# A change to a kernel

A Trainium2 kernel in Tile. Each change is traced through the code before it is run; then its result is given, and at the end why.

## The inputs

From the reference program:

~~~python
D_MODEL = 1024
BATCH = 1
SEQ = 256
DEPTH = 2
HEAD_DIM = 64
NSA_HEADS = 8
NSA_KV_HEADS = 2
NSA_GROUP = NSA_HEADS // NSA_KV_HEADS
MOBA_HEADS = 8
MIX_WIDTH = (NSA_HEADS + MOBA_HEADS) * HEAD_DIM
ROT_DIM = HEAD_DIM // 4
ROPE_THETA = 500000.0
CMP_LEN = 32
CMP_STRIDE = 16
CMP_HIDDEN = 256
SLC_BLOCK = 64
SLC_TOPN = 16
WINDOW = 512
MOBA_BLOCK = 256
MOBA_TOPK = 3
Q_BLOCK = 128
SLC_CHUNK = 128
MOBA_CHUNK = 32
D_FF = 2816
EPS = 1e-6
NEG = -1e30
FORCE_BONUS = 1e4
NSA_Q_COLS = NSA_HEADS * HEAD_DIM
NSA_KV_COLS = 3 * 2 * NSA_KV_HEADS * HEAD_DIM
NSA_GATE_COLS = NSA_HEADS * 3
MOBA_COLS = 3 * MOBA_HEADS * HEAD_DIM
IN_COLS = NSA_Q_COLS + NSA_KV_COLS + NSA_GATE_COLS + MOBA_COLS
RW_HEADS = 8
RW_HEAD_DIM = 64
RW_WIDTH = RW_HEADS * RW_HEAD_DIM
RW_DECAY_RANK = 64
RW_ICLR_RANK = 64
RW_GATE_RANK = 128
RW_COLS = 3 * RW_WIDTH + RW_DECAY_RANK + RW_ICLR_RANK + RW_GATE_RANK
RW_GN_EPS = 64e-5
RET_HEADS = 4
RET_QK_DIM = 64
RET_V_DIM = 128
RET_CHUNK = 128
def setup_inputs(seed=0):
    out = dict(first_inputs(seed))
    for name, value in second_inputs(seed + 1).items():
        if name != "x":
            out[name + "_2"] = value
    return out
def setup_inputs(seed=0):
    import zlib
    import numpy as np
    out = dict(_drawn_inputs(seed))
    spreads = {}
    factors = {'norm_ffn1': 3.579,
     'norm_mix': 4.318,
     'pos_ck': 8.0,
     'norm_ffn2': 4.128,
     'rw_w_up_2': 8.0,
     'rw_a0_2': 6.018,
     'rw_k_k_2': 4.867,
     'rw_k_a_2': 4.236,
     'rw_lnx_g_2': 5.402,
     'rw_lnx_b_2': 8.0,
     'sg_ln_g_2': 6.443,
     'sg_ln_b_2': 23.897,
     'ffn_conv_b_2': 4.942,
     'sg_b_2': 3.03}
    for name, (base, spread) in spreads.items():
        noise = np.random.default_rng([zlib.crc32(name.encode()), seed]).standard_normal(out[name].shape)
        drawn = base * np.exp(spread * noise) if base else spread * noise
        out[name] = __import__('jax').numpy.asarray(drawn.astype(out[name].dtype))
    for name, factor in factors.items():
        out[name] = (out[name] * factor).astype(out[name].dtype)
    return out
~~~

## The kernel

This version passes the check below. Parts that the changes do not touch are left out, as marked.

~~~python
import math
from contextlib import ExitStack
import numpy as np
import concourse.bass as bass
import concourse.tile as tile
from concourse import mybir
F32 = mybir.dt.float32
F32R = mybir.dt.float32r
BF16 = mybir.dt.bfloat16
U32 = mybir.dt.uint32
AF = mybir.ActivationFunctionType
ALU = mybir.AluOpType
AX = mybir.AxisListType
P = 128
D = 1024
S = 256
NT = 2
# ... lines 18 to 26 left out
def constants():
    f = np.float32
    c = {}
    i = np.arange(P)
    c["ident"] = np.eye(P)
    c["cmask"] = np.concatenate([np.zeros((P, P)), np.where(i[None, :] > i[:, None], NEG, 0.0)], 1)
    n = np.arange(16)
    t = np.arange(S).reshape(NT, P)
    ok = (16 * n[None, None] + 31 <= t[:, :, None]) & (n < 15)
    c["cneg"] = np.where(ok, 0.0, NEG).transpose(1, 0, 2).reshape(P, -1)
    c["c01"] = ok.astype(f).transpose(1, 0, 2).reshape(P, -1)
    c["bmask"] = (i[:, None] // 16 == np.arange(8)[None]).astype(f)
    def rope(inv):
        ang = np.arange(S, dtype=f)[:, None] * inv[None].astype(f)
        co, si = np.cos(ang), np.sin(ang)
        full = np.concatenate([co, co, -si, si], 1)
        return full.reshape(NT, P, -1).transpose(1, 0, 2).reshape(P, -1)
    c["rope1"] = rope(np.power(f(500000.0), -(np.arange(0, 16, 2, dtype=f) / f(16))))
    c["rope2"] = rope(f(1.0) / np.power(f(10000.0), np.linspace(0.0, 1.0, 32, dtype=f)))
    lg = np.log(1.0 - 2.0 ** (-5.0 - np.arange(4)))
    diff = i[None, :] - i[:, None]
    dec = np.where(diff[:, None] >= 0, np.exp(np.maximum(diff, 0)[:, None] * lg[None, :, None]), 0.0)
    c["rdec"] = (0.125 * dec).reshape(P, -1)
    c["rkdec"] = 0.125 * np.exp((127.0 - i)[:, None] * lg[None])
    qd = np.exp((i + 1.0)[None] * lg[:, None])
    c["rqdec"] = np.stack([np.repeat(qd[2 * a : 2 * a + 2], 64, axis=0) for a in range(2)], 1).reshape(P, -1)
    c["tri"] = -EM05 * ((i[:, None] <= i[None]).astype(f) - (i[:, None] <= 63))
    c["fcol"] = -EM05 * np.stack([i >= 64, i <= 63], 1)
    incl = (i[:, None] <= i[None]).astype(f)
# ... lines 56 to 61 stand in the diff
        o += v.shape[1]
        cols.append(v.astype(f))
    return np.ascontiguousarray(np.concatenate(cols, 1)), off
CST, COFF = constants()
UNIT = np.zeros((P, 16, 32), np.float32)
for _c in range(16):
    UNIT[:64, _c, _c] = 1.0
    UNIT[64:, _c, _c + 16] = 1.0
def lay_out(inputs):
    a = {k: np.asarray(v) for k, v in inputs.items()}
    out = {}
    out["cst"] = CST
    out["unit"] = UNIT.reshape(P, 512)
    out["x"] = a["x"].reshape(S, D)
    gs = [a[n][l].reshape(KD, P).T for n in NORMS for l in range(DEPTH)]
    out["gains"] = np.concatenate(gs, 1)
    out["pos"] = np.concatenate(
        [a[n][l].reshape(16, P).T for l in range(DEPTH) for n in ("pos_ck", "pos_cv")], 1
    )
    conv = np.concatenate([a["ffn_conv_w_2"], a["ffn_conv_b_2"][:, None]], 1)
# ... lines 82 to 84 left out
    out["rows"] = np.concatenate(
# ... lines 86 to 91 left out
    return {k: np.ascontiguousarray(v) for k, v in out.items()}
class Meter:
    def __init__(self):
        self.t = dict.fromkeys(("PE", "DVE", "ACT", "POOL", "SP"), 0.0)
        self.data, self.used, self.slot, self.cut, self.rings, self.last, self.func = {}, {}, {}, {}, {}, 0.0, None
# ... lines 97 to 101 left out
    def key(self, ap):
        name = ap.tensor.name
        div = self.cut.get(name)
        return name if div is None else (name, ap.offset // div % 2)
    def of(self, aps):
        return max((self.data.get(self.key(a), 0.0) for a in aps), default=0.0)
    def add(self, eng, op, args, kw):
        aps = [a for a in list(args) + list(kw.values()) if hasattr(a, "tensor") and hasattr(a, "free_size")]
        out = [a for a in (args[0] if args else kw.get("out"), kw.get("accum_out")) if a is not None]
        ins = [a for a in aps if all(a is not o for o in out)]
        start = max([self.t[eng]] + [self.data.get(self.key(a), 0.0) + 0.1 for a in ins]
                    + [self.slot.get(a.tensor.name, 0.0) for a in out])
        n = out[0].free_size()
        if op == "dma_start":
            self.t[eng] = start + (1.0 if eng == "POOL" else 0.05)
# ... lines 117 to 124 stand in the diff
                cost = (0.02 if op == "copy" else 0.06) + n * 0.00092
                func = args[2] if len(args) > 2 else None
                if func not in (None, AF.Copy, AF.Identity, AF.Square, self.func):
                    if (self.func, func) not in ((AF.Tanh, AF.Sigmoid), (AF.Sigmoid, AF.Tanh)):
                        cost += 1.3
                    self.func = func
            elif ALU.pow in args:
                cost = 0.3 + 0.16 * n
            else:
                cost = 0.04 + n * (0.0009 if op == "memset" else 0.0023)
            end = start + cost
            self.t[eng] = end
        for a in aps:
            name = a.tensor.name
            self.used[name] = max(self.used.get(name, 0.0), end)
        for a in out:
            k = self.key(a)
            self.data[k] = max(self.data.get(k, 0.0), end)
        if eng != "PE":
            self.last = max(self.last, end)
class Metered:
    def __init__(self, engine, name, meter):
        self.engine, self.name, self.meter = engine, name, meter
    def __getattr__(self, op):
        f = getattr(self.engine, op)
        def call(*args, **kw):
            self.meter.add(self.name, op, args, kw)
            return f(*args, **kw)
# ... lines 153 to 166 left out
NRAW, NSPLIT, AHEAD, PACE = 5, 6, 3, 1.0
class Builder:
    def __init__(self, tc, ctx, A, out):
        self.tc, self.A, self.out = tc, A, out
        self.meter = Meter()
        nc = self.nc = Engines(tc.nc, self.meter)
        self.cp = ctx.enter_context(tc.tile_pool(name="cp", bufs=1))
        self.wp = ctx.enter_context(tc.tile_pool(name="wp", bufs=NRAW))
        self.up = ctx.enter_context(tc.tile_pool(name="up", bufs=5))
# ... lines 176 to 182 left out
    def constants(self):
        nc, A = self.nc, self.A
# ... lines 185 to 187 left out
        self.ident = self.cp.tile([P, P], F32, name="ident")
# ... lines 189 to 192 left out
        for b in range(2):
            c = slice(b * 512, (b + 1) * 512)
            nc.sync.dma_start(self.x[0][:, c], A["x"][0:P, c])
            if b == 0:
                nc.scalar.dma_start(self.ident, A["cst"][:, 0:P])
                nc.scalar.dma_start(self.gains, A["gains"])
        nc.sync.dma_start(self.x[1], A["x"][P:2 * P])
        nc.vector.memset(self.mh, -0.5)
        nc.scalar.copy(self.small("warm", 8, 1), self.mh)
        nc.gpsimd.memset(self.dbd, 0.0)
        def rest():
            yield lambda: self.take_next >= 4
            nc.scalar.dma_start(self.cst, A["cst"][:, P:])
        self.begin(rest(), 0)
    def begin(self, gen, rank=0):
        self.tasks.append(Task(gen, rank))
        self.tasks.sort(key=lambda x: x.rank)
    def step(self, task):
        self.meter.last = self.meter.t["PE"]
# ... lines 212 to 216 left out
        if y is None:
            task.ready = self.meter.last + 0.1
        elif callable(y):
# ... lines 220 to 252 left out
    def c(self, name):
        o, n = COFF[name]
        return self.cst[:, o - P:o - P + n]
    def u(self, name, dt=F32, n=512):
        t = self.up.tile([P, n], dt, tag="u", bufs=NUNIT, name=name)
        return t
    def ps(self, name, tag="px"):
        bufs = 4 if tag == "px" else 2
        t = self.pp.tile([P, 512], F32, tag=tag, bufs=bufs, name=name)
        self.meter.new(t, tag, bufs)
        return t
    def small(self, name, n, bufs=4):
        return self.sp.tile([P, n], F32, tag=f"{name}", bufs=bufs, name=name)
# ... lines 266 to 271 left out
    def fetch(self, freed, pace=BIG):
        nc = self.nc
        while True:
            did = False
            if self.dma_next < len(self.plan) and self.dma_next < self.split_next + NRAW:
                ap, k, n = self.plan[self.dma_next]
                raw = self.wp.tile([P, 1024], F32, tag="raw", bufs=NRAW, name="raw")
# ... lines 279 to 285 left out
            if (i < self.dma_next and i < self.take_next + AHEAD and i < freed + NSPLIT
                    and max(m["DVE"], m["ACT"]) < m["PE"] + pace):
                _, k, n = self.plan[i]
                m = k * n
                raw = self.raws.pop(i)
                h = self.wp.tile([P, 1024], F32R, tag="wh", bufs=NSPLIT, name="wh")
                lo = self.wp.tile([P, 1024], F32R, tag="wl", bufs=NSPLIT, name="wl")
# ... lines 293 to 326 left out
    def proj(self, xT, kn, n, evac, tag="ps", head=False):
        ps = [self.ps(f"pj{t}", tag) for t in range(NT)]
        per = max(1, 1024 // n)
        first = min(NSPLIT - 1, kn // per) if head else 1
# ... lines 331 to 333 left out
        while k0 < kn:
# ... lines 335 to 351 left out
            k0, first = k, 1
    def accum(self, hT, kn, after, scale=1.0, tail=NSPLIT - 1):
# ... lines 354 to 358 left out
                acc[t] = [self.ps(f"acc{t}{b}", ("ps", "pq")[t]) for b in range(2)]
# ... lines 360 to 395 left out
    def mean_sq(self, t):
        ss = self.small("ss", 2)
        for b in range(2):
            yield from self.have(t, b)
            self.nc.scalar.activation(self.u("junk", BF16), self.half(t, b), AF.Square, scale=1.0 / 32,
                                      accum_out=ss[:, b:b + 1])
        v, r = self.small("xv", 1), self.small("xr", 1, 6)
        self.nc.gpsimd.tensor_scalar(v, ss[:, 0:1], ss[:, 1:2], EPS, ALU.add, ALU.add)
# ... lines 404 to 412 left out
    def norm(self, t, gi, scaled=False):
        nc = self.nc
        F = "p (k f) -> p k f"
        diag = self.ident
        if scaled:
            r = yield from self.mean_sq(t)
            yield
            diag = self.u("diag", F32, P)
            nc.vector.tensor_scalar(diag, self.ident, r, None, ALU.mult)
            yield
        xg = []
        for i in range(2):
            yield from self.have(t, i)
            pt = self.ps("pt")
            for k in range(4):
                c = slice(k * P, (k + 1) * P)
                if scaled:
                    nc.tensor.matmul(pt[:, c], self.half(t, i)[:, c], diag, start=True, stop=True)
                else:
                    nc.tensor.transpose(pt[:, c], self.half(t, i)[:, c], diag)
            g = self.gains[:, gi * KD + i * 4:gi * KD + i * 4 + 4, None].to_broadcast([P, 4, P])
            xg.append(self.u("xg").rearrange(F, f=P))
            nc.vector.tensor_tensor(xg[i], pt.rearrange(F, f=P), g, ALU.mult)
            nc.scalar.copy(self.xh[:, i * 4:i * 4 + 4, t], xg[i])
        for i in range(2):
            c = slice(i * 4, i * 4 + 4)
            nc.vector.tensor_tensor(self.xl[:, c, t], xg[i], self.xh[:, c, t].bitcast(F32), ALU.subtract)
        self.ready_xT[t] = True
        if not scaled:
            yield
            self.rstd[t] = yield from self.mean_sq(t)
# ... lines 444 to 446 left out
    def turned(self, name, src, m=512):
        pt = self.ps("pt")
        for k in range(m // P):
            self.nc.tensor.transpose(pt[:, k * P:(k + 1) * P], src[:, k * P:(k + 1) * P], self.ident)
        h, lo = self.u(name + "h", F32R), self.u(name + "l", F32R)
        self.nc.scalar.copy(h[:, :m], pt[:, :m])
        yield
        self.nc.vector.tensor_tensor(lo[:, :m], pt[:, :m], h[:, :m].bitcast(F32), ALU.subtract)
        v = "p (k f) -> p k f"
        return h.rearrange(v, f=P), lo.rearrange(v, f=P)
# ... lines 457 to 461 left out
    def ffn(self, after):
        nc = self.nc
        hT = {}
        def turn(h, s, t, n):
            yield [h]
            hT[s // 512, t] = yield from self.turned("hT", h, n)
        for s in range(0, DFF, 512):
# ... lines 469 to 473 left out
            def up(t, p):
                h = self.u("h")
                nc.vector.scalar_tensor_tensor(h[:, :n], p[:, :n], self.rstd[t], sg[t][:, :n], ALU.mult, ALU.mult)
                self.begin(turn(h, s, t, n))
            self.proj(self.xT, KD, n, gate, "ps", s == 0)
            self.proj(self.xT, KD, n, up, "pq")
        def get(k, t):
            self.need(lambda: (k // 4, t) in hT)
            h, lo = hT[k // 4, t]
            return h[:, k % 4], lo[:, k % 4]
        self.accum(get, DFF // P, after, 0.5)
    def residual(self, t, b, acc, scale=1.0):
        xv = self.half(t, b)
        if scale == 1.0:
            self.nc.vector.tensor_tensor(xv, acc, xv, ALU.add)
        else:
            self.nc.vector.scalar_tensor_tensor(xv, acc, scale, xv, ALU.mult, ALU.add)
        self.halves[t] = b + 1
    def rope(self, v, t, name, nh, dim):
# ... lines 493 to 495 left out
        def tab(o, n):
            return r[:, None, o:o + n].to_broadcast([P, nh, n])
        a = self.u("ropa")[:, :nh * dim].rearrange("p (h d) -> p h d", d=dim)
        b = self.u("ropb")[:, :nh * dim].rearrange("p (h d) -> p h d", d=dim)
        nc.vector.tensor_tensor(a, v[:, :, :dim], tab(0, dim), ALU.mult)
        nc.vector.tensor_tensor(b[:, :, :half], v[:, :, half:dim], tab(dim, half), ALU.mult)
        nc.vector.tensor_tensor(b[:, :, half:], v[:, :, :half], tab(dim + half, half), ALU.mult)
        nc.vector.tensor_tensor(v[:, :, :dim], a, b, ALU.add)
    def transpose4(self, name, src):
        pt = self.ps("pt")
        for k in range(4):
            self.nc.tensor.transpose(pt[:, k * P:(k + 1) * P], src[:, k * P:(k + 1) * P], self.ident)
# ... lines 508 to 542 stand in the diff
                    mn = self.small("mn", 2, 6)
                    for e in range(2):
                        c = slice(e * w, (e + 1) * w)
                        nc.vector.tensor_tensor_reduce(sm[:, c], ps[:, c], mask, op0=ALU.add, op1=ALU.min, scale=-0.125,
# ... lines 547 to 562 stand in the diff
            self.proj_plan(self.A["w_in"][l], 0, KD, c0, n)
        self.accum_plan(self.A["w_out"][l], 0, KD)
    def mixer1(self, l, after):
        nc, A = self.nc, self.A
        H64 = "p (h d) -> p h d"
        def group(name, n=512, m=None, then=None):
            r = []
            def evac(t, ps):
                r.append(self.u(name))
                nc.scalar.activation(r[t][:, :m or n], ps[:, :m or n], AF.Copy, scale=self.rstd[t])
                if then is not None:
# ... lines 574 to 597 stand in the diff
                yield [cds[t]]
# ... lines 599 to 675 stand in the diff
            self.rope(km[t].rearrange(H64, d=64), t, "rope1", 8, 16)
        qm = group("qm")
        for t in range(NT):
            self.rope(qm[t].rearrange(H64, d=64), t, "rope1", 8, 16)
        vm = group("vm")
        qmT, kmT = [], []
        def moba():
            yield lambda: (0, 1) in oT
            for t in range(NT):
# ... lines 685 to 719 stand in the diff
            h, lo = oT[k // 4, t]
# ... lines 721 to 728 stand in the diff
            self.wc.append(c)
    def compress(self, l, cT, kc_out, vc_out):
        nc, A = self.nc, self.A
        wk = self.u("wk")[:, :256].rearrange("p (a z d) -> p a z d", a=2, z=2)
        wv = self.u("wv")[:, :128].rearrange("p (a d) -> p a d", a=2)
# ... lines 734 to 761 stand in the diff
        for a in range(2):
            nc.tensor.matmul(pk[:, 0:32], wk[:, a].rearrange("p z d -> p (z d)"), hid[0][:, a], start=a == 0, stop=a == 1)
        for a in range(2):
            nc.tensor.matmul(pk[:, 64:128], hid[1][:, a], wv[:, a], start=a == 0, stop=a == 1)
        kc = self.u("kc")[:, :64].rearrange("p (g z n) -> p g z n", g=2, z=2)
        nc.gpsimd.memset(kc, 0.0)
        for z in range(2):
            nc.vector.tensor_copy(kc[z * 64:(z + 1) * 64, :, z], pk[z * 64:(z + 1) * 64, 0:32].rearrange("p (g n) -> p g n", g=2))
        vc = self.u("vc")
        nc.vector.tensor_tensor(vc.rearrange("p (h d) -> p h d", d=64), pk[:, None, 64:128].to_broadcast([P, 8, 64]),
                                self.c("bmask")[:, :, None].to_broadcast([P, 8, 64]), ALU.mult)
# ... lines 773 to 782 stand in the diff
                nc.tensor.matmul(sc[:, p * 32:(p + 1) * 32], qT[t][:, p], kc[0][:, p // 2].rearrange("p z n -> p (z n)"),
                                 start=True, stop=True)
            s = self.u("cs")[:, :P].rearrange(HN, n=16)
            neg = self.c("cneg")[:, None, t * 16:(t + 1) * 16].to_broadcast([P, 8, 16])
            one = self.c("c01")[:, None, t * 16:(t + 1) * 16].to_broadcast([P, 8, 16])
            nc.vector.scalar_tensor_tensor(s, sc[:, :P].rearrange(HN, n=16), 0.125, neg, ALU.mult, ALU.add)
            m = self.small("cm", 16, 2)
            nc.vector.tensor_reduce(m[:, :8], s, AX.X, ALU.max)
            nc.vector.tensor_tensor(s, s, m[:, :8, None].to_broadcast([P, 8, 16]), ALU.subtract)
            e = self.u("ce")
            ev = e[:, :P].rearrange(HN, n=16)
            nc.scalar.activation(ev, s, AF.Exp)
# ... lines 795 to 804 stand in the diff
            pt = self.ps("pt")
            nc.tensor.transpose(pt[:, :P], es[t][:, :P], self.ident)
            eT = self.u("eT")
            nc.scalar.copy(eT[:, :P], pt[:, :P])
# ... lines 809 to 818 stand in the diff
        yield
        for b in range(2):
            xv = self.half(t, b)
            self.nc.vector.scalar_tensor_tensor(xv, xv, r, g[b], ALU.mult, ALU.mult)
    def gain_row(self, name):
        g = [self.u("grow") for _ in range(2)]
        for b in range(2):
            self.nc.sync.dma_start(g[b], self.bcast(self.A[name][b * 512:(b + 1) * 512], 512))
        return g
    def conv_plan(self, l):
        w = self.A["ffn_w_up_2"][l]
        for f0 in range(0, DFF // P, 2):
# ... lines 831 to 833 left out
        self.accum_plan(self.A["ffn_w_down_2"][l], 0, DFF // P)
    def conv_ffn(self, l, after):
        nc, A = self.nc, self.A
        cv = self.u("conv")[:, :176].rearrange("p (k j) -> p k j", j=4)
        nc.sync.dma_start(cv, A["conv"][l].rearrange("p (k j) -> p k j", j=4))
        nk = DFF // P
        hT = {}
        for f0 in range(0, nk, 2):
            tags = ("ps", "pq") if f0 % 4 else ("px", "px")
            ps = {(half, f): self.ps("cf", tags[half]) for half in range(2) for f in range(2)}
            for k0 in (0, 4):
                for half in range(2):
# ... lines 846 to 848 left out
                    for f in range(2):
                        c = slice(f * P, (f + 1) * P)
                        for k in range(4):
                            self.mm3(ps[half, f][:, :S], wh[:, k, c], wl[:, k, c],
# ... lines 853 to 857 left out
            for f in range(2):
                self.begin(self.conv_gate(f0 + f, [ps[half, f] for half in range(2)], cv, hT))
        def get(k, t):
            self.need(lambda: k in hT)
            return [hT[k][:, o + t * P:o + (t + 1) * P] for o in (0, S)]
        self.accum(get, nk, after)
    def conv_gate(self, k, ps, cv, hT):
        nc = self.nc
        cs = self.u("cs")
        for half in range(2):
            pr = cv[:, half * (DFF // P) + k]
            o, c = ps[half][:, :S], cs[:, half * S:(half + 1) * S]
            nc.scalar.activation(c, o, AF.Identity, scale=pr[:, 2:3], bias=pr[:, 3:4])
        yield
        for half in range(2):
            pr = cv[:, half * (DFF // P) + k]
            o, c = ps[half][:, :S], cs[:, half * S:(half + 1) * S]
            nc.vector.scalar_tensor_tensor(c[:, 1:], o[:, :-1], pr[:, 1:2], c[:, 1:], ALU.mult, ALU.add)
            nc.vector.scalar_tensor_tensor(c[:, 2:], o[:, :-2], pr[:, 0:1], c[:, 2:], ALU.mult, ALU.add)
        yield
        nc.scalar.activation(cs[:, :S], cs[:, :S], AF.Silu)
        yield
        nc.vector.tensor_tensor(cs[:, :S], cs[:, :S], cs[:, S:], ALU.mult)
        h = self.u("h", F32R)
        nc.scalar.copy(h[:, :S], cs[:, :S])
        yield
        nc.vector.tensor_tensor(h[:, S:], cs[:, :S], h[:, :S].bitcast(F32), ALU.subtract)
        hT[k] = h
    def scaled(self, name, ps, t, n=512, func=AF.Copy):
# ... lines 887 to 889 left out
    def mixer2_plan(self, l):
        w_in, w_b = self.A["w_in_2"][l], self.A["w_branch_2"][l]
        def cols(c0, n=512):
            self.proj_plan(w_in, 0, KD, c0, n)
        def branch(b):
            for hf in range(2):
                self.proj_plan(w_b[b], 0, 4, hf * 512, 512)
# ... lines 897 to 903 left out
        self.accum_plan(self.A["w_out_2"][l], 0, KD)
    def shifted_mix(self, l, st, name, c0, n, eng):
# ... lines 906 to 916 left out
        def mix():
            for t in range(NT):
                yield [prev[t]]
                eng.tensor_tensor(prev[t][:, :n], prev[t][:, :n], p[t][:, :n], ALU.subtract)
                eng.tensor_tensor(prev[t][:, :n], prev[t][:, :n], mu[:, :n], ALU.mult)
                eng.tensor_tensor(p[t][:, :n], p[t][:, :n], prev[t][:, :n], ALU.add)
# ... lines 923 to 925 left out
    def mixer2(self, l, after):
        nc, A = self.nc, self.A
# ... lines 928 to 941 left out
        def group(name, func=AF.Copy):
            r = []
            self.proj(self.xT, KD, 512, lambda t, ps: r.append(self.scaled(name, ps, t, 512, func)))
            return r
# ... lines 946 to 952 left out
        def branch(b, hf):
            def get(kk, t):
                self.need(lambda: (b, t) in yT)
                h, lo = yT[b, t]
# ... lines 957 to 965 left out
        GT = {}
# ... lines 967 to 977 left out
        def get(kk, t):
            self.need(lambda: (kk // 4, t) in GT)
            h, lo = GT[kk // 4, t]
            return h[:, kk % 4], lo[:, kk % 4]
        self.accum(get, KD, after, 1.0, 4)
    def retention(self, qk, rv, rg, done):
        nc = self.nc
        F = "p (k f) -> p k f"
# ... lines 986 to 988 left out
        kd = self.u("kd")
# ... lines 990 to 1004 left out
        qs = self.u("qs")[:, :256].rearrange(F, f=P)
        nc.vector.tensor_tensor(qs, qkT[1][:, 0:2], self.c("rqdec").rearrange(F, f=P), ALU.mult)
        yield
        for t in range(NT):
# ... lines 1009 to 1022 left out
            for par in range(2):
                p = self.ps("py")
# ... lines 1025 to 1032 left out
                for j in range(2):
                    h = 2 * j + par
                    nc.scalar.activation(y[:, h * P:(h + 1) * P], p[:, j * P:(j + 1) * P], AF.Square,
                                         accum_out=ss[:, h:h + 1])
# ... lines 1037 to 1045 left out
    def gating(self, l, su, sv, done):
        nc, A = self.nc, self.A
# ... lines 1048 to 1080 left out
    def rw_init(self, l, st):
        nc, A = self.nc, self.A
# ... lines 1083 to 1095 left out
    def rw_ranks(self, l, st):
# ... lines 1097 to 1101 left out
        for t in range(NT):
            pt = self.ps("pt")
# ... lines 1104 to 1152 left out
    def rw_keys(self, l, st):
# ... lines 1154 to 1178 left out
        kr, BT, KT, Kh = [], [], [], []
# ... lines 1180 to 1186 left out
        for t in range(NT):
            BT.append(self.transpose4("BT", bh[t]))
            x = self.up.tile([P, 4, 2, P], F32, tag="kr", name="kr")
            kr.append(x)
            pt = self.ps("pt")
# ... lines 1192 to 1195 left out
        F = "p (k f) -> p k f"
# ... lines 1197 to 1203 left out
        for t in range(NT):
            for par in range(2):
# ... lines 1206 to 1211 left out
                pv = pL.rearrange(F, f=P)
# ... lines 1213 to 1222 left out
        Lc = self.up.tile([P, 32, 32], F32, tag="kr", name="Lc")
        src = sysd.rearrange("b y s t -> (b y) s t")
        for hf in range(2):
            nc.sync.dma_start(Lc[hf * 64:hf * 64 + 64], src)
        nc.gpsimd.memset(Lc.rearrange("p s t -> p (s t)")[:, 0::33], 1.0)
        T = self.u("T").rearrange("p (c t) -> p c t", c=16)
        nc.sync.dma_start(T, self.A["unit"].rearrange("p (c t) -> p c t", c=16))
        st.update(kr=kr, BT=BT, Bh=bh, off=off, Lc=Lc, T=T)
        for t in range(NT):
            sq, kh = self.u("sq"), self.u("kh")
# ... lines 1233 to 1241 left out
    def rw_queries(self, l, st):
# ... lines 1243 to 1245 left out
        r, pin, kr = st["r"], st["pin"], st["kr"]
# ... lines 1247 to 1250 left out
        for t in range(NT):
            pt = self.ps("pt")
# ... lines 1253 to 1269 left out
    def rw_products(self, l, st):
# ... lines 1271 to 1273 left out
        kr, BT, KT, v, mrb = (st[n] for n in ("kr", "BT", "KT", "v", "m"))
# ... lines 1275 to 1297 left out
    def rw_chain(self, l, st, done):
# ... lines 1299 to 1303 left out
        kr, off, T, Lc = (st[n] for n in ("kr", "off", "T", "Lc"))
        lnx = self.row(l, "lnx_g"), self.row(l, "lnx_b")
        tmp = self.u("Tt")
# ... lines 1307 to 1330 left out
        for t in range(NT):
# ... lines 1332 to 1349 left out
            if t == 0:
# ... lines 1351 to 1358 left out
                pv = pN.rearrange("p (j f) -> p j f", f=P)
# ... lines 1360 to 1400 left out
def phase_list():
    ph = []
# ... lines 1403 to 1409 left out
def emit(tc, A, out, upto=None):
# ... lines 1411 to 1465 left out
def kernel(**inputs):
# ... lines 1467 to 1470 left out
    A = {
# ... lines 1472 to 1478 left out
~~~

## The check

Each version is built for the chip and then run in the instruction-level simulator with its race detector on. The run must end, and the outputs must be finite and agree with the reference within bounds. A version can fail by a data race, a semaphore race, a deadlock, NaN or inf, wrong values, a read of memory that it has not written, or a refusal by the build. The simulator fills memory that was never written with NaN and refuses most reads of bytes that still belong to an earlier tile. Tile gives a tile its slot at its first write; tiles of one tag take their slots in the order in which the code first writes them, while other ready work may be reordered; a deadlock over slots is found when the kernel is built.

## Change 1, to the kernel above

~~~diff
--- before.py
+++ after.py
@@ -56,6 +56,8 @@
     strict = (i[:, None] < i[None]).astype(f)
     c["mk3"] = np.concatenate([incl, strict, incl], 1)
     c["moff"] = strict * (i[:, None] // 32 < i[None] // 32)
+    j = np.arange(64)
+    c["pair"] = (i[:, None] // 64 == j[None] // 32) & (i[:, None] % 32 == j[None] % 32)
     off, cols, o = {}, [], 0
     for k, v in c.items():
         off[k] = (o, v.shape[1])
@@ -117,8 +119,14 @@
             end = start + n * out[0].partition_size() * 4e-6 / 0.35 + 2.0
         else:
             if eng == "PE":
-                f = 2 if op == "transpose" else 4 if args[2].dtype == F32 else 1
-                cost = f * max(n, args[1].free_size() if f == 4 else 0) / 2400 + 0.003
+                m = args[1].free_size()
+                if op == "transpose":
+                    cost = n / 1200
+                elif args[2].dtype == F32:
+                    cost = max(n, m) / 600 * (1.0 if m > 64 else 0.6 if m > 32 else 0.3)
+                else:
+                    cost = max(n, 2 * m) / 2400
+                cost += 0.003
             elif eng == "DVE":
                 cost = 0.07 + max(a.free_size() for a in aps) / 960
             elif eng == "ACT":
@@ -508,35 +516,45 @@
         o = self.u(name)
         self.nc.scalar.copy(o, pt)
         return o.rearrange("p (k f) -> p k f", f=P)
-    def attend(self, jobs):
+    def attend(self, jobs, place, factor, fresh):
         nc = self.nc
         sms, pes, ptss = {}, {}, {}
-        for i in range(len(jobs) + 3):
-            if i >= 3:
-                t, units = jobs[i - 3]
-                for pts, (_, v, pv, _) in zip(ptss.pop(i - 3), units):
-                    out = pv()
+        for i in range(len(jobs) + 4):
+            if i >= 4:
+                t, j, units = jobs[i - 4]
+                n = t + 1
+                pts = ptss.pop(i - 4)
+                todo = []
+                for u in range(2):
                     for e in range(2):
-                        for kb in range(t + 1):
-                            k = e * (t + 1) + kb
-                            nc.tensor.matmul(out[e], pts[:, k * P:(k + 1) * P], v(e, kb), start=kb == 0, stop=kb == t)
+                        for kb in range(n):
+                            o = place(t, 2 * j + u, e) if fresh else place(t, j, u)
+                            k = e * n + kb
+                            first = fresh and kb == 0
+                            last = kb == n - 1 and (fresh or e == 1)
+                            todo.append(((u, kb, e) if fresh else (e, kb, u), o, units[u][1](e, kb),
+                                         pts[u][:, k * P:(k + 1) * P], first, last))
+                for _, o, v, w, first, last in sorted(todo, key=lambda x: x[0]):
+                    nc.tensor.matmul(o, v, w, start=first, stop=last, skip_group_check=True)
             if 1 <= i <= len(jobs):
-                t, units = jobs[i - 1]
+                t, j, units = jobs[i - 1]
                 w = P * (t + 1)
                 pes[i - 1] = []
-                for (sm, mn), (_, _, _, sums) in zip(sms.pop(i - 1), units):
+                sums = self.small("sums", 4)
+                for u, (sm, mn) in enumerate(sms.pop(i - 1)):
                     pe = self.u("pe")
                     for e in range(2):
                         c = slice(e * w, (e + 1) * w)
                         nc.scalar.activation(pe[:, c], sm[:, c], AF.Exp, scale=-1.0, bias=mn[:, e:e + 1],
-                                             accum_out=sums()[e])
+                                             accum_out=sums[:, 2 * u + e:2 * u + e + 1])
                     pes[i - 1].append(pe)
+                pes[i - 1].append(sums)
             if i < len(jobs):
-                t, units = jobs[i]
+                t, j, units = jobs[i]
                 w = P * (t + 1)
                 mask = self.c("cmask")[:, 256 - w:256]
                 sms[i] = []
-                for score, _, _, _ in units:
+                for score, _ in units:
                     ps = self.ps("sc")
                     score(ps, w)
                     sm = self.u("sm")
@@ -547,16 +565,25 @@
                                                        scalar=BIG, accum_out=mn[:, e:e + 1])
                     sms[i].append((sm, mn))
             if 2 <= i <= len(jobs) + 1:
-                t, units = jobs[i - 2]
-                ptss[i - 2] = []
-                for pe in pes.pop(i - 2):
+                t, j, units = jobs[i - 2]
+                w = P * (t + 1)
+                *pe2, sums = pes[i - 2]
+                r = self.small("rsum", 4)
+                factor(t, j, r, sums)
+                for u, pe in enumerate(pe2):
+                    v = pe[:, :2 * w].rearrange("p (e f) -> p e f", e=2)
+                    nc.vector.tensor_tensor(v, v, r[:, 2 * u:2 * u + 2, None].to_broadcast([P, 2, w]), ALU.mult)
+            if 3 <= i <= len(jobs) + 2:
+                t, j, units = jobs[i - 3]
+                ptss[i - 3] = []
+                for pe in pes.pop(i - 3)[:2]:
                     n = 2 * (t + 1)
                     pt = self.ps("pt")
                     for k in range(n):
                         nc.tensor.transpose(pt[:, k * P:(k + 1) * P], pe[:, k * P:(k + 1) * P], self.ident)
                     pts = self.u("pts")
                     nc.scalar.copy(pts[:, :n * P], pt[:, :n * P])
-                    ptss[i - 2].append(pts)
+                    ptss[i - 3].append(pts)
             yield
     def mixer1_plan(self, l):
         for c0, n in ((512, 512), (1024, 280), (0, 512), (1816, 512), (1304, 512), (2328, 512)):
@@ -574,24 +601,24 @@
                     then(t, ps, r[t])
             self.proj(self.xT, KD, n, evac, "ps", name == "kv1")
             return r
-        cT = [self.up.tile([P, 3, S], F32, tag="kr", name="cT") for i in range(2)]
+        cT = [self.u("cT").rearrange("p (j g n) -> p j g n", j=16, g=2) for i in range(2)]
+        pos = self.small("pos", 32, 2)
+        nc.gpsimd.dma_start(pos, A["pos"][:, l * 32:(l + 1) * 32])
         for i in range(2):
-            nc.gpsimd.memset(cT[i], 0.0)
-            o = (l * 2 + i) * 16
-            pv = cT[i][:, 2, 0:32].rearrange("p (j z) -> p j z", z=2)[:, :, 0]
-            nc.gpsimd.dma_start(pv, A["pos"][:, o:o + 16])
-        cds, kds, gt = [], [], []
-        def twice(t, ps, kv):
-            cd = self.u("cd").rearrange("p (a z d) -> p a z d", z=2, d=64)
-            nc.gpsimd.tensor_copy(cd, kv[:, 0:256].rearrange(H64, d=64)[:, :, None, :].to_broadcast([P, 4, 2, 64]))
-            cds.append(cd)
+            nc.gpsimd.memset(cT[i][:, 8:16, :, 15:16], 0.0)
+        gt = []
         def gates(t, ps, kv):
             g = self.small("gate", 24, 2)
             nc.scalar.activation(g, ps[:, 256:280], AF.Sigmoid, scale=self.rstd[t])
             gt.append(g.rearrange("p (h c) -> p h c", c=3))
-        kv1 = group("kv1", then=twice)
-        kT, qT, qrT, kc, vc = [], [], [], [], []
-        o_nsa = [self.u("onsa") for t in range(NT)]
+        cds, kds = [], []
+        def twice(o, src, n):
+            nc.gpsimd.tensor_copy(o, src.rearrange(H64, d=64)[:, :, None, :].to_broadcast([P, n, 2, 64]))
+        def doubled(t, ps, kv):
+            cds.append(self.u("cd").rearrange("p (a z d) -> p a z d", z=2, d=64))
+            twice(cds[t], kv[:, 0:256], 4)
+        kv1 = group("kv1", then=doubled)
+        kc, vc, qT, kh, kl, qst = [], [], [], [], [], {}
         oT = {}
         def keys():
             for t in range(NT):
@@ -599,77 +626,101 @@
                 pt = self.ps("pt")
                 for k in range(4):
                     nc.tensor.transpose(pt[:, k * P:(k + 1) * P], cds[t][:, k].rearrange("p z d -> p (z d)"), self.ident)
-                pv = pt.rearrange("p (i g f) -> p i g f", i=2, g=2)
+                pv = pt.rearrange("p (i g n j z) -> p i z j g n", i=2, g=2, n=8, z=2)
                 for i in range(2):
-                    nc.scalar.copy(cT[i][0:64, 0:2, t * P:(t + 1) * P], pv[0:64, i])
-                    if t == 0:
-                        nc.scalar.copy(cT[i][64:128, 0:2, 0:P - 1], pv[64:128, i, :, 1:])
-                    else:
-                        nc.scalar.copy(cT[i][64:128, 0:2, P - 1:2 * P - 1], pv[64:128, i])
+                    for z in range(2):
+                        r = slice(z * 64, (z + 1) * 64)
+                        for hf in range(2):
+                            n0 = 1 if hf and t == 0 else 0
+                            o = cT[i][r, hf * 8:hf * 8 + 8, :, 8 * t + n0 - hf:8 * t + 8 - hf]
+                            at = pos[r, i * 16 + hf * 8:i * 16 + hf * 8 + 8, None, None].to_broadcast([64, 8, 2, 8 - n0])
+                            nc.vector.tensor_tensor(o, pv[r, i, z, :, :, n0:], at, ALU.add)
                 yield
             yield from self.compress(l, cT, kc, vc)
         self.begin(keys())
         kv2 = group("kv2", 280, 256, gates)
         for t in range(NT):
-            kd = self.u("kd").rearrange("p (a z d) -> p a z d", z=2, d=64)
-            for i, src in ((0, kv1[t][:, 256:384]), (1, kv2[t][:, 0:128])):
+            kds.append(self.u("kd").rearrange("p (a z d) -> p a z d", z=2, d=64))
+            for e, src in enumerate((kv1[t][:, 256:384], kv2[t][:, 0:128])):
                 self.rope(src.rearrange(H64, d=64), t, "rope1", 2, 16)
-                nc.gpsimd.tensor_copy(kd[:, 2 * i:2 * i + 2],
-                                      src.rearrange(H64, d=64)[:, :, None, :].to_broadcast([P, 2, 2, 64]))
-            kds.append(kd)
+                twice(kds[t][:, 2 * e:2 * e + 2], src, 2)
         qs = group("qn")
         def vs(e, kb, g):
             return kv1[kb][:, 384 + g * 64:448 + g * 64] if e == 0 else kv2[kb][:, 128 + g * 64:192 + g * 64]
+        def stacked(t, hf):
+            qi = self.u("qi", F32R).rearrange("p (h z d) -> p h z d", z=2, d=64)
+            q = qs[t][:, hf * 256:(hf + 1) * 256].rearrange(H64, d=64)
+            nc.scalar.copy(qi[:, :, 0], q)
+            yield
+            nc.vector.tensor_tensor(qi[:, :, 1], q, qi[:, :, 0].bitcast(F32), ALU.subtract)
+            yield
+            pt = self.ps("pt")
+            for h in range(4):
+                nc.tensor.transpose(pt[:, h * P:(h + 1) * P], qi[:, h].rearrange("p z d -> p (z d)").bitcast(F32),
+                                    self.ident)
+            o = self.u("qst", F32R)
+            nc.scalar.copy(o, pt)
+            qst[t, hf] = o.rearrange("p (h f) -> p h f", f=P)
+        def split_oT(b, t, p):
+            h, lo = self.u("oTh", F32R), self.u("oTl", F32R)
+            nc.scalar.copy(h, p)
+            yield
+            nc.vector.tensor_tensor(lo, p, h.bitcast(F32), ALU.subtract)
+            v = "p (k f) -> p k f"
+            oT[b, t] = h.rearrange(v, f=P), lo.rearrange(v, f=P)
         def nsa():
             yield lambda: vc
+            for g in range(2):
+                kh.append(self.u("kh", F32R).rearrange("p (e k f) -> p e k f", e=2, k=2))
+                kl.append(self.u("kl", F32R).rearrange("p (e k f) -> p e k f", e=2, k=2))
             for t in range(NT):
-                kT.append(self.transpose4("kT", kds[t].rearrange("p a z d -> p (a z d)")))
+                pt = self.ps("pt")
+                for k in range(4):
+                    nc.tensor.transpose(pt[:, k * P:(k + 1) * P], kds[t][:, k].rearrange("p z d -> p (z d)"), self.ident)
+                pv = pt.rearrange("p (e g f) -> p g e f", g=2, e=2)
+                for g in range(2):
+                    nc.scalar.copy(kh[g][:, :, t], pv[:, g])
                 qT.append(self.transpose4("qT", qs[t]))
                 self.rope(qs[t].rearrange(H64, d=64), t, "rope1", 8, 16)
+                for g in range(2):
+                    nc.vector.tensor_tensor(kl[g][:, :, t], pv[:, g], kh[g][:, :, t].bitcast(F32), ALU.subtract)
                 yield
             for t in range(NT):
-                qrT.append(self.transpose4("qrT", qs[t]))
-            yield
-            sums = [self.small("sums", 16) for t in range(NT)]
-            pvs = {}
-            def pv_of(t):
-                if t not in pvs:
-                    pvs[t] = [self.ps("pv", "pq") for _ in range(2)]
-                return pvs[t]
+                for hf in range(2):
+                    yield from stacked(t, hf)
+            yield
+            out = {}
+            def out_of(t):
+                if t not in out:
+                    out[t] = self.ps("pv", "pq")
+                return out[t]
             def unit(t, h):
-                g, b = h // 4, 64 * (h % 2)
+                g = h // 4
                 def score(ps, w):
-                    for kb in range(t + 1):
-                        nc.tensor.matmul(ps[:, :2 * w].rearrange("p (e f) -> p e f", e=2)[:, :, kb * P:(kb + 1) * P],
-                                         qrT[t][b:b + 64, h // 2], kT[kb][b:b + 64, g::2], start=True, stop=True)
-                return (score, lambda e, kb: vs(e, kb, g), lambda: [x[:, h * 64:(h + 1) * 64] for x in pv_of(t)],
-                        lambda: [sums[t][:, e * 8 + h:e * 8 + h + 1] for e in range(2)])
-            jobs = [(t, [unit(t, 2 * j), unit(t, 2 * j + 1)]) for t in range(NT) for j in range(4)]
-            cmp = self.compressed(qT, kc, vc, gt, o_nsa)
+                    q = qst[t, g][:, h % 4]
+                    nc.tensor.matmul(ps[:, :2 * w], q, kh[g][:, :, 0:t + 1], start=True, stop=False)
+                    nc.tensor.matmul(ps[:, :2 * w], q, kl[g][:, :, 0:t + 1], start=False, stop=True)
+                return score, lambda e, kb: vs(e, kb, g)
+            def factor(t, j, r, sums):
+                nc.gpsimd.tensor_tensor(r.rearrange("p (u e) -> p u e", e=2), gt[t][:, 2 * j:2 * j + 2, 1:3],
+                                        sums.rearrange("p (u e) -> p u e", e=2), ALU.divide)
+            jobs = [(t, j, [unit(t, 2 * j), unit(t, 2 * j + 1)]) for t in range(NT) for j in range(4)]
+            cmp = self.compressed(qT, kc, vc, gt, out_of)
             n = 0
-            for y in self.attend(jobs):
+            def place(t, j, x):
+                return out_of(t)[64 * x:64 * x + 64, j * P:(j + 1) * P]
+            for y in self.attend(jobs, place, factor, False):
                 yield y
                 n += 1
-                if n in (2, 3, 4):
+                if n in (1, 2):
                     for z in cmp:
                         yield z
                         break
-                for t, at in ((0, 7), (1, 11)):
+                if n == 3:
+                    yield from cmp
+                for t, at in ((0, 8), (1, 12)):
                     if n == at:
-                        for z in cmp:
-                            yield z
-                        r = self.small("rsum", 16, 2)
-                        nc.vector.reciprocal(r, sums[t])
-                        for e in range(2):
-                            re = r[:, e * 8:(e + 1) * 8]
-                            nc.vector.tensor_tensor(re, re, gt[t][:, :, e + 1], ALU.mult)
-                            tmp = self.u("tmp")
-                            nc.vector.tensor_tensor(tmp.rearrange(H64, d=64), pvs[t][e].rearrange(H64, d=64),
-                                                    re[:, :, None].to_broadcast([P, 8, 64]), ALU.mult)
-                            nc.gpsimd.tensor_tensor(o_nsa[t], o_nsa[t], tmp, ALU.add)
-            yield
-            for t in range(NT):
-                oT[0, t] = yield from self.turned("oT", o_nsa[t])
+                        self.begin(split_oT(0, t, out[t]), 0)
         self.begin(nsa())
         km = group("km")
         for t in range(NT):
@@ -685,35 +736,29 @@
                 kmT.append(self.transpose4("kmT", km[t]))
                 qmT.append(self.transpose4("qmT", qm[t]))
                 yield
-            sums = [self.small("sums", 16) for t in range(NT)]
-            pvs = {}
-            def pv_of(t):
-                if t not in pvs:
-                    pvs[t] = self.ps("pv", "px")
-                return pvs[t]
-            def unit(t, j, par):
-                hs = [4 * j + par, 4 * j + 2 + par]
-                b = 64 * par
+            out = {}
+            def place(t, j, x):
+                if t not in out:
+                    out[t] = self.ps("pv", "px")
+                return out[t][64 * x:64 * x + 64, j * P:(j + 1) * P]
+            def unit(t, j):
                 def score(ps, w):
-                    for e, h in enumerate(hs):
+                    for e in range(2):
+                        b = 64 * e
                         for kb in range(t + 1):
-                            nc.tensor.matmul(ps[:, e * w + kb * P:e * w + (kb + 1) * P], qmT[t][b:b + 64, h // 2],
-                                             kmT[kb][b:b + 64, h // 2], start=True, stop=True)
-                return (score, lambda e, kb: vm[kb][:, hs[e] * 64:(hs[e] + 1) * 64],
-                        lambda: [pv_of(t)[:, h * 64:(h + 1) * 64] for h in hs], lambda: [sums[t][:, h:h + 1] for h in hs])
+                            nc.tensor.matmul(ps[:, e * w + kb * P:e * w + (kb + 1) * P], qmT[t][b:b + 64, j],
+                                             kmT[kb][b:b + 64, j], start=True, stop=True)
+                return score, lambda e, kb: vm[kb][:, (2 * j + e) * 64:(2 * j + e + 1) * 64]
+            def factor(t, j, r, sums):
+                nc.vector.reciprocal(r, sums)
             n = 0
-            for y in self.attend([(t, [unit(t, j, 0), unit(t, j, 1)]) for t in range(NT) for j in range(2)]):
+            for y in self.attend([(t, j, [unit(t, 2 * j), unit(t, 2 * j + 1)]) for t in range(NT) for j in range(2)],
+                                 place, factor, True):
                 yield y
                 n += 1
-                for t, at in ((0, 5), (1, 7)):
+                for t, at in ((0, 6), (1, 8)):
                     if n == at:
-                        r = self.small("rsum", 16, 2)
-                        nc.vector.reciprocal(r[:, :8], sums[t][:, :8])
-                        om = self.u("om")
-                        nc.vector.tensor_tensor(om.rearrange(H64, d=64), pvs[t].rearrange(H64, d=64),
-                                                r[:, :8, None].to_broadcast([P, 8, 64]), ALU.mult)
-                        yield
-                        oT[1, t] = yield from self.turned("oT", om)
+                        self.begin(split_oT(1, t, out[t]), 0)
         self.begin(moba())
         def get(k, t):
             self.need(lambda: (k // 4, t) in oT)
@@ -721,8 +766,8 @@
             return h[:, k % 4], lo[:, k % 4]
         self.accum(get, KD, after, 1.0, 4)
     def load_wc(self, l):
-        i, q = divmod(len(self.wc), 4)
-        if i < 2:
+        q, i = divmod(len(self.wc), 2)
+        if q < 4:
             c = self.up.tile([P, 4, 256], F32, tag="kr", name="wc")
             w = self.A[("w_ck1", "w_cv1")[i]][l, q * 512:(q + 1) * 512]
             self.nc.sync.dma_start(c, w.rearrange("(k p) f -> p k f", p=P))
@@ -734,28 +779,33 @@
         for z in range(2):
             nc.gpsimd.dma_start(wk[:, :, z], A["w_ck2"][l].rearrange("(a p) d -> p a d", p=P))
         nc.gpsimd.dma_start(wv, A["w_cv2"][l].rearrange("(a p) d -> p a d", p=P))
-        hid, loads = [], self.wc
-        for i in range(2):
-            ph = self.ps("ph")
-            for q in range(4):
-                raw = loads[i * 4 + q]
-                yield [raw]
+        loads = self.wc
+        ph = self.ps("ph")
+        for q in range(4):
+            yield [loads[2 * q], loads[2 * q + 1]]
+            for k in (0, 2):
+                for i in range(2):
+                    for r in range(2):
+                        jj = q * 4 + k + r
+                        c = 32 * (2 * i + r)
+                        nc.tensor.matmul(ph[c:c + 32, :256], cT[i][:, jj].rearrange("p g n -> p (g n)"),
+                                         loads[2 * q + i][:, k + r], start=jj < 2, stop=jj >= 14, skip_group_check=True)
+                if k == 0:
+                    yield
+            for _ in range(2):
                 self.load_wc(l)
-                for k in range(4):
-                    jj = q * 4 + k
-                    rhs = cT[i][:, :, 2 * jj:2 * jj + 225:16]
-                    for hh in range(2):
-                        nc.tensor.matmul(ph[:, hh * 48:hh * 48 + 45], raw[:, k, hh * P:(hh + 1) * P], rhs,
-                                         start=jj == 0 and hh == 0, stop=jj == 15, skip_group_check=True)
-            bias = self.small("cbias", 2)
-            phv = ph[:, :96].rearrange("p (a f) -> p a f", a=2)[:, :, :45].rearrange("p a (g n) -> p a g n", g=3)
-            nc.vector.tensor_copy(bias, phv[:, :, 2, 0])
-            nrep = 1 if i == 0 else 4
-            hk = self.u("hk")[:, :2 * 2 * nrep * 16].rearrange("p (a g r n) -> p a g r n", a=2, g=2, r=nrep)
-            nc.gpsimd.memset(hk, 0.0)
+        hs = self.u("hs")
+        nc.scalar.copy(hs[:, :256], ph[:, :256])
+        yield
+        pt = self.ps("pt")
+        for a in range(2):
+            nc.tensor.matmul(pt[:, a * 64:(a + 1) * 64], hs[:, a * P:(a + 1) * P], self.c("pair"), start=True, stop=True)
+        pv = pt[:, :P].rearrange("p (a i g n) -> p a i g n", a=2, i=2, g=2)
+        hid = []
+        for i, nrep in ((0, 1), (1, 4)):
+            hk = self.u("hk")[:, :64 * nrep].rearrange("p (a g r n) -> p a g r n", a=2, g=2, r=nrep)
             for a in range(2):
-                src = phv[:, a, 0:2, None, :].to_broadcast([P, 2, nrep, 15])
-                nc.scalar.activation(hk[:, a, :, :, 0:15], src, AF.Gelu_apprx_tanh, bias=bias[:, a:a + 1])
+                nc.scalar.activation(hk[:, a], pv[:, a, i, :, None].to_broadcast([P, 2, nrep, 16]), AF.Gelu_apprx_tanh)
             hid.append(hk.rearrange("p a g r n -> p a (g r n)"))
         yield
         pk = self.ps("pk")
@@ -773,10 +823,10 @@
         kc_out.append(kc)
         vc_out.append(vc)
         yield
-    def compressed(self, qT, kc, vc, gt, o_nsa):
+    def compressed(self, qT, kc, vc, gt, out_of):
         nc = self.nc
         HN = "p (h n) -> p h n"
-        es, ms = [], []
+        es = []
         for t in range(NT):
             sc = self.ps("sc")
             for p in range(4):
@@ -795,10 +845,9 @@
             nc.vector.tensor_tensor(ev, ev, one, ALU.mult)
             nc.vector.tensor_reduce(m[:, 8:16], ev, AX.X, ALU.add)
             nc.vector.tensor_scalar_max(m[:, 8:16], m[:, 8:16], 1.0)
-            nc.vector.reciprocal(m[:, 0:8], m[:, 8:16])
-            nc.vector.tensor_tensor(m[:, 0:8], m[:, 0:8], gt[t][:, :, 0], ALU.mult)
+            nc.gpsimd.tensor_tensor(m[:, 0:8], gt[t][:, :, 0], m[:, 8:16], ALU.divide)
+            nc.vector.tensor_tensor(ev, ev, m[:, 0:8, None].to_broadcast([P, 8, 16]), ALU.mult)
             es.append(e)
-            ms.append(m)
         yield
         eTs = []
         for t in range(NT):
@@ -809,10 +858,10 @@
             eTs.append(eT)
         yield
         for t in range(NT):
-            po = self.ps("po")
-            nc.tensor.matmul(po, eTs[t][:, :P], vc[0], start=True, stop=True)
-            nc.vector.tensor_tensor(o_nsa[t].rearrange("p (h d) -> p h d", d=64), po.rearrange("p (h d) -> p h d", d=64),
-                                    ms[t][:, 0:8, None].to_broadcast([P, 8, 64]), ALU.mult)
+            for j in range(4):
+                c = slice(j * P, (j + 1) * P)
+                nc.tensor.matmul(out_of(t)[:, c], vc[0][:, c], eTs[t][:, :P], start=True, stop=False,
+                                 skip_group_check=True)
         yield
     def row_norm(self, t, g):
         r = yield from self.mean_sq(t)
~~~

### Trace

1. Hunks in order.
 - `constants`: adds column block `pair` [128,64] to `cst`.
 - `Meter.add`: cost formulas only.
 - `attend`: one more pipeline stage; normalises `pe` before transposing; writes PV transposed, through `place`, with `skip_group_check=True`.
 - `mixer1` setup: `cT` moves from tag "kr" to tag "u", laid out [128,16,2,16]; `pos` becomes a small tile; only column 15 of j 8..15 is memset.
 - `keys`: position added during PSUM evacuation.
 - `nsa`: F32R `kh`, `kl`, `qst`; one "pq" bank per t, `out_of(t)`; `factor` on Pool.
 - `moba`: one "px" bank per t, `fresh=True`.
 - `load_wc`: index order exchanged.
 - `compress`: `ph` uses four 32-partition groups, then `pair` sums them.
 - `compressed`: e is scaled by gate/sum, and its product goes into `out_of(t)`.

2. `pair`: bool, but `cols.append(v.astype(f))` converts it. Row i matches j when i//64 == j//32 and i%32 == j%32, so rows r=0 and r=1 of branch i are summed. `ph` rows start at c = 32*(2*i+r): 0, 32, 64, 96. This agrees.

3. Is every byte of `cT` written before `compress` reads it? For hf=0: t=0 writes n 0..7 and t=1 writes n 8..15. For hf=1: t=0 has n0=1 and writes 0..6; t=1 writes 7..14; n=15 is the memset. Both z halves write their own 64 partitions. 16*2*16 = 512 columns fill the tile. Column 15 yields finite hidden values that `cneg` and `c01` mask. Complete. Operands: `pv` is PSUM and `pos` is SBUF, so the VectorE instruction has one PSUM input. `pos[r, i*16+hf*8 ...]` stays within 32 columns, matching the `lay_out` order ck, cv per layer.

4. `ph` written bits. `start=jj < 2`: jj=0 goes with r=0 and jj=1 with r=1, so each quadrant receives exactly one start per i, at its first matmul. Later jj (2, 9, 15) have start False. The Trainium skill's PSUM page says a start clears the bank only in the quadrants the output touches, so four groups in separate quadrants do not clear one another. Sound. `hs` is copied afterwards, all 128 partitions and 256 columns written.

5. `load_wc`: `q, i = divmod(len, 2)` gives order ck0, cv0, ck1, ..., and `loads[2 * q + i]` reads the same order. After each q two more are requested, capped by q<4. The initial count of loads stands in left-out lines; no verdict from it.

6. `kh`/`kl`: `pv` is p g e f and `kh[g][:, :, t]` is [128,2,128]: shapes agree. `qst` stacks q-high in rows 0..63 and q-low in 64..127, against keys doubled over both halves, so two F32R matmuls give the full product. For t=0 the moving operand is 2*1*128 = 256 = 2w columns; for t=1 it is 512. Both fit one bank. The second matmul, start False, covers exactly the columns of the first. Fine. `kl` slice t is written by VectorE before `unit` reads it, and Tile tracks both accesses.

7. `attend` indices. NSA has 8 jobs; job 3 (t=0) does PV at i=7, after which n=8; job 7 does it at i=11, n=12. This matches `(0, 8), (1, 12)`. MoBA has 4 jobs: job 1 at i=5, n=6; job 3 at i=7, n=8. Matches. `sums` gets four columns 2u+e before `factor` at the next stage. `factor` on Pool reads `gt` and `sums`, both SBUF, so Pool touches no PSUM there.

8. MoBA written bits. Keys sort as (u, kb, e). For t=1, u=0: kb=0 e=0 start (partitions 0..63), kb=0 e=1 start (64..127), then kb=1 for both. u=1 starts only after u=0's additions are finished. A later start clears bits but not data, and nothing is added to finished columns again. `split_oT` reads correct data. Closed by the sort key.

9. NSA written bits: does the compressed product survive until the PV additions? Order first. `cmp` takes its first step at n=1, its second at n=2, and `yield from cmp` runs it out at n=3, while the first PV is at i=4. So compressed is traced first, and the overlap on `out_of(t)` together with PE program order keeps it first. The writer is:
 `for j in range(4): ... nc.tensor.matmul(out_of(t)[:, c], vc[0][:, c], eTs[t][:, :P], start=True, stop=False, skip_group_check=True)`.
 Output is 128 partitions by 128 columns; the [128,512] F32 tile is one 2 KiB bank.
 - j=0: start clears all bits in four quadrants; sets columns 0..127.
 - j=1: start clears the whole bank again, including 0..127; sets 128..255.
 - j=2: same; only 256..383 set.
 - j=3: same; only 384..511 set.
 The data of all four remains, but after the loop the bits are set only for columns 384..511.

10. Following that to the additions. With `fresh` False, `first = fresh and kb == 0` is False for every PV matmul. Job (t=0, j=0): keys (e, kb, u); first is e=0, kb=0, u=0 into `out_of(0)[0:64, 0:128]`. Its bits are clear, so the PSUM page's rule makes it overwrite and set them; the compressed product of head 0 is gone. u=1 overwrites partitions 64..127, head 1. e=1 then adds to e=0. Job j=1 does the same to columns 128..255 and j=2 to 256..383. Job j=3 finds bits set and adds properly. At t=1, j=0: e=0 kb=0 overwrites, and the other three add. So heads 0..5 lose the gated compressed branch for both t; heads 6 and 7 keep it. Could anything restore the bits between? VectorE and ScalarE do not change them, and no other matmul targets this tile before the PV stage. `skip_group_check=True` switches off a group check, so a refusal from that check is not shown.

11. Do the values matter? The lost term is sigmoid gate times the compressed softmax average, previously added into `o_nsa`, for six of eight NSA heads. All outputs stay finite, since overwritten data is replaced by valid PV sums. It feeds `split_oT`, then `accum` with `w_out`, then the residual.

12. Remaining places. "pq" has two slots and two `out_of` tiles; later "pq" writers wait for the `split_oT` reads. The "u" demand grows with `qi`, `qst`, `kh`, `kl` while NUNIT is left out, so a slot cycle cannot be formed from printed lines.

13. Weighing: the cleared bits in step 9 are certain on every schedule, silent and finite; slot concerns are only possible. The forecast is wrong values, with the residual doubt being whether the lost branch is small enough for the bounds.

Verdict before the run: it gives wrong values (chance of passing: 7 in 100).

### Result

The version was refused by the build.

~~~text
AssertionError: tensor_tensor on nc.gpsimd: divide with in0 dt.float32, in1 dt.float32 and out dt.float32 has no Pool-engine datapath: with a floating-point out the Pool engine runs only pow, or add, subtract and mult on floating-point inputs (neuron-cc: NCC_IBIR766 "the Pool engine only supports pow/add/subtract/mult for float TensorTensor", or NCC_IXCG966 / NCC_IXCG083 when in0 is a 32- or 64-bit integer); use nc.vector.tensor_tensor
  line 221, in step: y = next(task.gen)
  line 716, in nsa: for z in cmp:
  line 848, in compressed: nc.gpsimd.tensor_tensor(m[:, 0:8], gt[t][:, :, 0], m[:, 8:16], ALU.divide)
  line 160, in call: return f(*args, **kw)
~~~

## Trying a fix

The message refuses an ALU.divide of float32 inputs to float32 in a `tensor_tensor` on nc.gpsimd: for a `tensor_tensor` with a floating-point out Pool has only pow, add, subtract and mult. Its line 848 is the change's `nc.gpsimd.tensor_tensor(m[:, 0:8], gt[t][:, :, 0], m[:, 8:16], ALU.divide)` in compressed, reached from nsa at line 716. The change's factor in nsa holds the same divide and would be refused next. Each needs gate/sum without a Pool divide; a VectorE reciprocal followed by a multiply is the form that passed before. The refusal also stopped the build ahead of the fault in steps 9 and 10: start=True in all four j clears the bits of earlier columns, so PV overwrites heads 0 to 5. Only j == 0 may start; the others then find clear bits and overwrite.

~~~diff
--- before.py
+++ after.py
@@ -703,6 +703,7 @@
                 return score, lambda e, kb: vs(e, kb, g)
             def factor(t, j, r, sums):
-                nc.gpsimd.tensor_tensor(r.rearrange("p (u e) -> p u e", e=2), gt[t][:, 2 * j:2 * j + 2, 1:3],
-                                        sums.rearrange("p (u e) -> p u e", e=2), ALU.divide)
+                nc.vector.reciprocal(r, sums)
+                rv = r.rearrange("p (u e) -> p u e", e=2)
+                nc.vector.tensor_tensor(rv, rv, gt[t][:, 2 * j:2 * j + 2, 1:3], ALU.mult)
             jobs = [(t, j, [unit(t, 2 * j), unit(t, 2 * j + 1)]) for t in range(NT) for j in range(4)]
             cmp = self.compressed(qT, kc, vc, gt, out_of)
@@ -846,5 +847,6 @@
             nc.vector.tensor_reduce(m[:, 8:16], ev, AX.X, ALU.add)
             nc.vector.tensor_scalar_max(m[:, 8:16], m[:, 8:16], 1.0)
-            nc.gpsimd.tensor_tensor(m[:, 0:8], gt[t][:, :, 0], m[:, 8:16], ALU.divide)
+            nc.vector.reciprocal(m[:, 0:8], m[:, 8:16])
+            nc.vector.tensor_tensor(m[:, 0:8], m[:, 0:8], gt[t][:, :, 0], ALU.mult)
             nc.vector.tensor_tensor(ev, ev, m[:, 0:8, None].to_broadcast([P, 8, 16]), ALU.mult)
             es.append(e)
@@ -861,5 +863,5 @@
             for j in range(4):
                 c = slice(j * P, (j + 1) * P)
-                nc.tensor.matmul(out_of(t)[:, c], vc[0][:, c], eTs[t][:, :P], start=True, stop=False,
+                nc.tensor.matmul(out_of(t)[:, c], vc[0][:, c], eTs[t][:, :P], start=j == 0, stop=False,
                                  skip_group_check=True)
         yield
~~~

No Pool divide is left at a printed place, and reciprocal with multiply gives the same factors from SBUF operands. With one start per bank all 512 columns keep their bits set, so every PV matmul adds to the compressed product. No tile is added. The remaining risk is what the build had not reached: the score matmul's operand shapes at t=1, and the slots of tag u, whose count is left out. A pass is more likely than not. Chance of passing: 73 in 100.

The patched version failed with a data race.

~~~text
PsumBankConflict: PSUM bank conflict (core 0): PE WRITE(sc_2850) and the earlier PE WRITE(sc_2850) both use PSUM bank 4, partitions 0-31, and nothing orders them: the earlier instruction is PE instruction #1466 and engine PE is only synchronized with PE instructions through #1445. PSUM collision: two Tensor Engine matmuls from different row tiles (stationary operands at SBUF partitions 0 and 64, tiling mode 64x128) write the same PSUM bank quadrant (partitions 0-127 and 0-127) without ordering. The PE array runs different row tiles of one tiling mode concurrently; on trn2 this is NRT error 1004 (PSUM_COLLISION) at 4 or more fp32 columns per matmul and silently wrong sums at 1-2 columns. Order the two with a semaphore wait, or put them on different banks. (neuron-cc's scheduler fences such pairs, in a pass concourse does not run; Tile serializes the accesses to each PSUM bank.)
[cut]
~~~

### A second try, on top of the first

The refusal is gone, and a fault that it hid shows: the first cause held, and its patch fell short. The message names two TensorE writes to sc_2850, bank 4, with stationary operands at SBUF partitions 0 and 64. In moba, score loops over e with `b = 64 * e` and reads `qmT[t][b:b + 64, j]`, so both row tiles write one ps tile with only queue order between them. The change set this off by pairing adjacent heads; before, one parity filled a tile. The nsa scores use 128 rows. The repair restores one parity per unit: head 4j+2e+par. Parity u then picks the output partitions and 2j+e the columns, so place takes (2j+e, u). The key becomes (e, kb, u); with (u, kb, e), the start of e=1 would clear the bits of e=0 before kb=1 adds.

~~~diff
--- before.py
+++ after.py
@@ -529,9 +529,9 @@
                     for e in range(2):
                         for kb in range(n):
-                            o = place(t, 2 * j + u, e) if fresh else place(t, j, u)
+                            o = place(t, 2 * j + e if fresh else j, u)
                             k = e * n + kb
                             first = fresh and kb == 0
                             last = kb == n - 1 and (fresh or e == 1)
-                            todo.append(((u, kb, e) if fresh else (e, kb, u), o, units[u][1](e, kb),
+                            todo.append(((e, kb, u), o, units[u][1](e, kb),
                                          pts[u][:, k * P:(k + 1) * P], first, last))
                 for _, o, v, w, first, last in sorted(todo, key=lambda x: x[0]):
@@ -743,16 +743,16 @@
                     out[t] = self.ps("pv", "px")
                 return out[t][64 * x:64 * x + 64, j * P:(j + 1) * P]
-            def unit(t, j):
+            def unit(t, j, par):
+                b = 64 * par
                 def score(ps, w):
                     for e in range(2):
-                        b = 64 * e
                         for kb in range(t + 1):
-                            nc.tensor.matmul(ps[:, e * w + kb * P:e * w + (kb + 1) * P], qmT[t][b:b + 64, j],
-                                             kmT[kb][b:b + 64, j], start=True, stop=True)
-                return score, lambda e, kb: vm[kb][:, (2 * j + e) * 64:(2 * j + e + 1) * 64]
+                            nc.tensor.matmul(ps[:, e * w + kb * P:e * w + (kb + 1) * P], qmT[t][b:b + 64, 2 * j + e],
+                                             kmT[kb][b:b + 64, 2 * j + e], start=True, stop=True)
+                return score, lambda e, kb: vm[kb][:, (4 * j + 2 * e + par) * 64:(4 * j + 2 * e + par + 1) * 64]
             def factor(t, j, r, sums):
                 nc.vector.reciprocal(r, sums)
             n = 0
-            for y in self.attend([(t, j, [unit(t, 2 * j), unit(t, 2 * j + 1)]) for t in range(NT) for j in range(2)],
+            for y in self.attend([(t, j, [unit(t, j, 0), unit(t, j, 1)]) for t in range(NT) for j in range(2)],
                                  place, factor, True):
                 yield y
~~~

Each sc tile in moba now has one row tile, as in the kernel that passed. For every e, u=0 and u=1 start in separate quadrants and finish both kb before e=1 starts, so no sum loses its bits. The nsa placement and key are unchanged, and the number of jobs and tiles stays. The build ended and the nsa lines raised nothing before this race; what is left is wrong values or a later fault in lines not yet reached. Chance of passing: 85 in 100.

The patched version passed the check.

The patched version passed in the simulator; it was not run on a chip. This confirms the three repairs together and cures the faults. No run tested `start=j == 0` against `start=True`, so that the lost heads would have failed the bounds is not proven. Given up are the Pool placement of gate over sum and the pairing of adjacent heads in MoBA's units; the transposed PV output and the compressed product in PSUM stay.

## Why change 1 failed

The build's own message gives the rule for a floating-point `tensor_tensor` on Pool, and divide lies outside it. Before the change, both quotients were formed by reciprocal and mult on VectorE.

The first try's run showed a second fault. Its rule stands in that run's message and on the Trainium skill's PSUM page: matmuls from different row tiles of one tiling mode may not write one bank quadrant unordered. The older `b = 64 * par`, one parity to a `ps` tile, had protected MoBA's scores.

On a chip. The build refuses this version, so no program exists and nothing reaches a chip.

The trace in hindsight. Step 7 stopped short: what it says is true, but it passed `factor` with "both SBUF, so Pool touches no PSUM there", which tests the memory and leaves out the operation. No step tested the Pool divide in `compressed`. The diff showed the place: both removed versions were `nc.vector.reciprocal` plus `ALU.mult`, and the printed Pool `tensor_tensor` it also removed used `ALU.add`. The message's list of legal operations was the missing fact. Step 13's forecast of wrong values was therefore false as to the way of failing: the build stopped before any value was computed.

Step 9's fault follows from the PSUM page's clearing rule, but no run showed it alone: the build stopped before it, and the first try had already changed the start flag. The patched version, with `start=j == 0`, passed.

No step visited MoBA's `score` either. Its `b = 64 * e` against the removed `b = 64 * par` was printed in the diff, and the first try's run stopped there. Step 8 holds for the order and layout it traced; the patched version puts both e of one u on the same partitions, so the key (u, kb, e) would no longer do there, and it became (e, kb, u).

To carry over. When a change moves an elementwise instruction to `nc.gpsimd` or gives it a new ALU operation there, check the operation and the dtypes against what Pool supports, as well as whether its operands are in SBUF; here float divide was refused while add, subtract, mult and pow are allowed. When it regroups matmuls of fewer than 128 rows, check also that those writing one PSUM bank quadrant start at the same SBUF partition, or are ordered by more than their place in the queue.
